# A change to a kernel

A Trainium2 kernel in Tile. Each change is traced through the code before it is run; then its result is given, and at the end why.

## The inputs

From the reference program:

~~~python
D_MODEL = 1024
BATCH = 1
SEQ = 1024
DEPTH = 2
CHUNK = 64
N_EVEN = (DEPTH + 1) // 2
N_ODD = DEPTH // 2
EPS = 1e-6
LRU_WIDTH = D_MODEL // 2
LRU_HEADS = 8
LRU_HEAD_DIM = LRU_WIDTH // LRU_HEADS
LRU_CONV = 4
LRU_C = 8.0
SCONV_WIDTH = D_MODEL // 2
SCONV_K = 3
EVEN_IN = 2 * LRU_WIDTH + 3 * SCONV_WIDTH
SPLIT_EVEN = (LRU_WIDTH, 2 * LRU_WIDTH, 2 * LRU_WIDTH + SCONV_WIDTH, 2 * LRU_WIDTH + 2 * SCONV_WIDTH)
EVEN_MIX = LRU_WIDTH + SCONV_WIDTH
POOL_WIDTH = D_MODEL // 2
POOL_WINDOWS = (2, 4, 8, 16)
POOL_GROUPS = len(POOL_WINDOWS)
POOL_GROUP = POOL_WIDTH // POOL_GROUPS
HGRN_WIDTH = D_MODEL // 2
HGRN_HEADS = 4
HGRN_DK = HGRN_WIDTH // HGRN_HEADS
HGRN_DV = HGRN_WIDTH // HGRN_HEADS
ODD_IN = POOL_WIDTH + 4 * HGRN_WIDTH
SPLIT_ODD = (POOL_WIDTH, POOL_WIDTH + HGRN_WIDTH, POOL_WIDTH + 2 * HGRN_WIDTH, POOL_WIDTH + 3 * HGRN_WIDTH)
ODD_MIX = POOL_WIDTH + HGRN_WIDTH
FFN_DIM = 256 * ((8 * D_MODEL // 3 + 255) // 256)
FFN_K = 3
~~~

The reference program's inputs, by name, type and shape:

~~~text
x: float32 [1, 1024, 1024]
g_mix: float32 [2, 1024]
g_ffn: float32 [2, 1024]
g_final: float32 [1024]
w_in_even: float32 [1, 1024, 2560]
w_out_even: float32 [1, 1024, 1024]
lru_conv_w: float32 [1, 4, 512]
lru_conv_b: float32 [1, 512]
lru_wa: float32 [1, 8, 64, 64]
lru_ba: float32 [1, 512]
lru_wi: float32 [1, 8, 64, 64]
lru_bi: float32 [1, 512]
lru_lambda: float32 [1, 512]
sconv_w: float32 [1, 3, 512]
w_in_odd: float32 [1, 1024, 2560]
w_out_odd: float32 [1, 1024, 1024]
pool_w: float32 [1, 4, 128, 128]
pool_scale: float32 [1, 512]
hgrn_lb_logits: float32 [1, 512]
hgrn_norm_g: float32 [1, 512]
ffn_w_up: float32 [2, 1024, 2816]
ffn_w_gate: float32 [2, 1024, 2816]
ffn_conv_w: float32 [2, 3, 2816]
ffn_conv_b: float32 [2, 2816]
ffn_w_down: float32 [2, 2816, 1024]
~~~

## The kernel

This version passes the check below.

~~~python
from contextlib import ExitStack, nullcontext
import numpy as np
import concourse.bass as bass
import concourse.tile as tile
from concourse import mybir
from concourse.masks import make_identity
from concourse._compat import with_exitstack
F32 = mybir.dt.float32
F32R = mybir.dt.float32r
U8 = mybir.dt.uint8
AF = mybir.ActivationFunctionType
ALU = mybir.AluOpType
P = 128
S = 1024
D = 1024
KT = D // P
FFN = 2816
NF = FFN // P
EPS = 1e-6
WIN = (2, 4, 8, 16)
LEVELS = (1, 2, 4, 8, 16, 32, 64)
CHUNKS = ((11, 11), (9, 9))
KODD = (3, 4, 5, 6, 2, 1, 0, 7)
NEVEN = tuple(t for i in range(4) for t in (i, 4 + i)) + tuple(t for i in range(4) for t in (8 + i, 16 + i, 12 + i))
ORDER = "H0 f2 g0 q1 O0 H1 q3 g1 q2 H2 f3 g2 O1 g3 H3 u2 O2 u3 P2 P3 u1 O3 P1 u0"
YAT = (3, 4, 7, 8)
_PCOLS = [
    ("g_mix", 16), ("g_ffn", 16), ("g_final", 8),
    ("lru_conv_w", 16), ("lru_conv_b", 4), ("lru_ba", 4), ("lru_bi", 4), ("lru_lambda", 4),
    ("sconv_w", 12), ("pool_scale", 4), ("hgrn_lb_logits", 4), ("hgrn_norm_g", 4),
    ("ffn_conv_w", 2 * 3 * NF), ("ffn_conv_b", 2 * NF),
]
PCOL = {}
_o = 0
for _n, _w in _PCOLS:
    PCOL[_n] = _o
    _o += _w
NPC = _o
@with_exitstack
def trunk_kernel(ctx, tc, xT, wie, wout, wio, wv, wug, wdn, wgate, wpool, params, masks, pinv, yT):
    nc = tc.nc
    cpool = ctx.enter_context(tc.tile_pool(name="cpool", bufs=1))
    rawp = ctx.enter_context(tc.tile_pool(name="rawp", bufs=3))
    whp = ctx.enter_context(tc.tile_pool(name="whp", bufs=5))
    qp = ctx.enter_context(tc.tile_pool(name="qp", bufs=41))
    pm = ctx.enter_context(tc.tile_pool(name="pm", bufs=3, space=bass.MemoryType.PSUM))
    pa = ctx.enter_context(tc.tile_pool(name="pa", bufs=2, space=bass.MemoryType.PSUM))
    dp = ctx.enter_context(tc.tile_pool(name="dp", bufs=1, space=bass.MemoryType.DRAM))
    V, A, G, T = nc.vector, nc.scalar, nc.gpsimd, nc.tensor
    prm = cpool.tile([P, NPC], F32, name="prm")
    nc.sync.dma_start(prm, params)
    def pc(name, i):
        c = PCOL[name] + i
        return prm[:, c:c + 1]
    def pcs(name, n):
        c = PCOL[name]
        return prm[:, c:c + n]
    ident = cpool.tile([P, P], F32, name="ident")
    make_identity(nc, ident)
    ones = cpool.tile([P, P], F32, name="ones")
    V.memset(ones, 1.0)
    ones_r = cpool.tile([P, P], F32R, name="ones_r")
    V.tensor_copy(ones_r, ones)
    warm = cpool.tile([P, 8], F32, name="warm")
    A.activation(warm, ones[:, :8], AF.Copy)
    wps = pa.tile([P, 4, P], F32, tag="aux", name="wps")
    for j in range(16):
        T.matmul(wps[:, j % 4, :], ones, ones, start=True, stop=True)
    V.tensor_copy(warm, wps[:, 0, :8])
    mhalf = cpool.tile([P, 8], F32, name="mhalf")
    V.memset(mhalf, -0.5)
    msk = cpool.tile([P, 15, P], U8, name="msk")
    xsp = dp.tile([D, S], F32, name="xsp")
    cnt = [0]
    def uid(s):
        cnt[0] += 1
        return f"{s}_{cnt[0]}"
    def wtile(s):
        return qp.tile([P, S], F32, tag="q", name=uid(s))
    class Halves:
        def __init__(self, s):
            self.t = [qp.tile([P, S], F32R, tag="q", name=uid(s)) for _ in range(2)]
        def __getitem__(self, key):
            p, a, c = key
            return self.t[a][p, c]
    def hltile(s):
        return Halves(s)
    def optile(s):
        return qp.tile([P, 2, 512], F32R, tag="q", name=uid(s))
    def split(dst, src, gcol=None):
        if gcol is None:
            A.activation(dst[:, 0, :], src, AF.Copy)
            V.tensor_tensor(dst[:, 1, :], src, dst[:, 0, :].bitcast(F32), ALU.subtract)
        else:
            A.activation(dst[:, 0, :], src, AF.Identity, scale=gcol)
            V.scalar_tensor_tensor(dst[:, 1, :], src, gcol, dst[:, 0, :].bitcast(F32), ALU.mult, ALU.subtract)
    def split2(dst, sl, src):
        A.activation(dst[:, 0, sl], src, AF.Copy)
        V.tensor_tensor(dst[:, 1, sl], src, dst[:, 0, sl].bitcast(F32), ALU.subtract)
    def rawtile():
        return rawp.tile([P, S], F32, tag="raw", name=uid("raw"))
    def wunit(src, cols):
        raw = rawtile()
        nc.sync.dma_start(raw[:, :cols], src)
        wt = whp.tile([P, 2, 512], F32R, tag="wh", name=uid("wh"))
        split(wt[:, :, :cols], raw[:, :cols])
        return wt
    def block(ws, rhs, parts, evac, prep=None, hooks=None, late=False):
        ps = {}
        nk = sum(parts)
        bounds = []
        k0 = 0
        for pt in parts:
            bounds.append((k0, k0 + pt))
            k0 += pt
        for bi, (k0, k1) in enumerate(bounds):
            if prep is not None:
                for k in range(k0, k1):
                    prep(k)
            for i, w in enumerate(ws):
                if k0 == 0:
                    ps[i] = pm.tile([P, 2, 512], F32, tag="ps", name=uid("ps"))
                if hooks and (bi, i) in hooks:
                    hooks[bi, i]()
                wt = wunit(w[:, k0 * P:k1 * P], (k1 - k0) * P)
                for n in range(2):
                    for k in range(k0, k1):
                        c = slice((k - k0) * P, (k - k0 + 1) * P)
                        for a, b in ((0, 0), (0, 1), (1, 0)):
                            T.matmul(ps[i][:, n, :], wt[:, a, c], rhs[k][:, b, n * 512:(n + 1) * 512],
                                     start=(k == 0 and a == 0 and b == 0), stop=(k == nk - 1 and a == 1))
                if k1 == nk and not late:
                    evac(i, ps[i].rearrange("p a b -> p (a b)"))
        if late:
            for i in range(len(ws)):
                evac(i, ps[i].rearrange("p a b -> p (a b)"))
    def stat_add(ss, i, x):
        if i == 0:
            A.activation(ss[:, :S], x[:, :S], AF.Square)
        else:
            sq = wtile("sq")
            A.activation(sq[:, :S], x[:, :S], AF.Square)
            V.tensor_tensor(ss[:, :S], ss[:, :S], sq[:, :S], ALU.add)
    def norm_cols(ss):
        ms = cpool.tile([P, 8], F32, tag="ms", bufs=2, name=uid("ms"))
        for hf in range(2):
            pt = pa.tile([P, 4, P], F32, tag="aux", name=uid("pst"))
            for j in range(4):
                c = (hf * 4 + j) * P
                T.matmul(pt[:, j, :], ss[:, c:c + P], ones, start=True, stop=True)
            V.tensor_scalar(ms[:, hf * 4:hf * 4 + 4], pt[:, :, 0], 1.0 / D, EPS, ALU.mult, ALU.add)
        rc = cpool.tile([P, 8], F32, tag="rc", bufs=2, name=uid("rc"))
        G.tensor_tensor(rc, ms, mhalf, ALU.pow)
        return rc
    def norm_bcast(rc):
        dg = wtile("dg")
        V.tensor_tensor(dg[:, :S].rearrange("p (a b) -> p a b", b=P), ident[:, None, :].broadcast_to((P, 8, P)),
                        rc[:, :, None].broadcast_to((P, 8, P)), ALU.mult)
        dh = hltile("dh")
        split(dh, dg[:, :S])
        rb = cpool.tile([P, S], F32, tag="rb", name=uid("rb"))
        for hf in range(2):
            sl = slice(hf * 512, hf * 512 + 512)
            pb = pa.tile([P, 512], F32, tag="aux", name=uid("psb"))
            for b in range(2):
                T.matmul(pb, ones_r, dh[:, b, sl], start=(b == 0), stop=(b == 1))
            A.activation(rb[:, sl], pb, AF.Copy)
        return rb
    def load_x(src, i):
        t = wtile("x")
        nc.sync.dma_start(t[:, :S], src[i * P:(i + 1) * P, :])
        return t
    def col4(s):
        return cpool.tile([P, 4], F32, name=s)
    def small_tables():
        lam = pcs("lru_lambda", 4)
        ab, nab, e, den, s1, s2, acc, cc, ncc = (col4(n) for n in
                                               ("ab", "nab", "e1", "den", "s1", "s2", "acc", "cc", "ncc"))
        ec = col4("ec")
        V.memset(ec, float(np.e))
        V.scalar_tensor_tensor(ab, lam, -1.0, lam, ALU.mult, ALU.max)
        V.tensor_scalar(nab, ab, -1.0, 0.0, ALU.mult, ALU.add)
        G.tensor_tensor(e, ec, nab, ALU.pow)
        V.tensor_scalar(den, e, 1.0, 2.0, ALU.mult, ALU.add)
        V.reciprocal(den, den)
        V.tensor_tensor(s1, e, den, ALU.mult)
        V.tensor_tensor(s2, s1, s1, ALU.mult)
        V.memset(acc, 1.0 / 17.0)
        for d in (15, 13, 11, 9, 7, 5, 3, 1):
            V.tensor_tensor(acc, acc, s2, ALU.mult)
            V.tensor_scalar(acc, acc, 1.0, 1.0 / d, ALU.mult, ALU.add)
        V.tensor_tensor(acc, acc, s1, ALU.mult)
        V.tensor_scalar(den, lam, -1.0, 0.0, ALU.mult, ALU.max)
        V.scalar_tensor_tensor(acc, acc, 2.0, den, ALU.mult, ALU.add)
        V.tensor_scalar(cc, acc, 8.0, 0.0, ALU.mult, ALU.add)
        V.tensor_scalar(ncc, acc, -8.0, 0.0, ALU.mult, ALU.add)
        lg = pcs("hgrn_lb_logits", 4)
        d0, pe, pr, lb, ol = (col4(n) for n in ("d0", "pe", "pr", "lb", "ol"))
        V.tensor_tensor(d0, lg, lg, ALU.subtract)
        A.activation(pe, d0, AF.Exp)
        V.reciprocal(pr, pe)
        V.tensor_tensor(pr, pr, pe, ALU.mult)
        V.tensor_tensor(lb, pr, pr, ALU.subtract)
        V.tensor_scalar(ol, lb, -1.0, 1.0, ALU.mult, ALU.add)
        return cc, ncc, lb, ol
    def op(ops, pr, j, src, gcol=None):
        ops[pr, j] = optile("op")
        split(ops[pr, j], src, gcol)
    def build_lo(ops, j, lo, g):
        ta = wtile("ta")
        b12, n1 = ta[:, 0:512], ta[:, 512:S]
        op(ops, 1, j, lo[:, 0:512], g)
        A.activation(b12, lo[:, 512:S], AF.Copy, scale=g)
        V.scalar_tensor_tensor(n1, lo[:, 0:512], g, b12, ALU.mult, ALU.subtract)
        op(ops, 5, j, n1, -1.0)
        return b12, n1
    def build_hi(ops, j, lo_, hi, g2):
        b12, n1 = lo_
        x21, x22 = hi[:, 0:512], hi[:, 512:S]
        tb = wtile("tb")
        t2, t3 = tb[:, 0:512], tb[:, 512:S]
        stt = V.scalar_tensor_tensor
        def s6():
            stt(t2, x22, g2, n1, ALU.mult, ALU.add)
            op(ops, 6, j, t2)
        def s3():
            op(ops, 3, j, x22, g2)
        def s7():
            stt(t3, x22, g2, b12, ALU.mult, ALU.subtract)
            op(ops, 7, j, t3)
        def s2():
            op(ops, 2, j, x21, g2)
        def s4():
            stt(t3, x21, g2, t2, ALU.mult, ALU.subtract)
            op(ops, 4, j, t3)
        return [s6, s3, s7, s2, s4]
    def quad(w1, w2, np_, ops, fin, hooks=None):
        c = np_ * P
        raws = []
        early = tc.high_priority(offset=120) if hooks else nullcontext()
        with early:
            for w in (w1, w2):
                raw = rawtile()
                nc.sync.dma_start(raw[:, :2 * c], w)
                raws += [raw[:, 0:c], raw[:, c:2 * c]]
            a11, a12, a21, a22 = raws
            sa, sb = wtile("sa"), wtile("sb")
            s1, s3, s2, s4 = sa[:, 0:c], sa[:, 512:512 + c], sb[:, 0:c], sb[:, 512:512 + c]
            G.tensor_tensor(s1, a21, a22, ALU.add)
            G.tensor_tensor(s3, a11, a21, ALU.subtract)
            G.tensor_tensor(s2, a22, s3, ALU.subtract)
            G.tensor_tensor(s4, a12, s2, ALU.subtract)
        X = pa.tile([P, 512], F32, tag="aux", name=uid("X"))
        ZY = pm.tile([P, 2, 512], F32, tag="ps", name=uid("ZY"))
        Z, Y = ZY[:, 0, :], ZY[:, 1, :]
        r1, g = wtile("r1"), wtile("g")
        def mm(pr, src, bank, first):
            if hooks and pr in hooks:
                hooks[pr]()
            with tc.high_priority(offset=60) if hooks else nullcontext():
                wt = whp.tile([P, 2, 512], F32R, tag="wh", name=uid("wh"))
                split(wt[:, :, :c], src)
            for j in range(np_):
                for a, b in ((0, 0), (0, 1), (1, 0)):
                    T.matmul(bank, wt[:, a, j * P:j * P + P], ops[pr, j][:, b, :],
                             start=(first and j == 0 and a == 0 and b == 0), stop=(j == np_ - 1 and a == 1),
                             skip_group_check=not first)
        mm(1, a11, X, True)
        A.activation(r1[:, 0:512], X, AF.Copy)
        mm(5, s1, Y, True)
        A.activation(g[:, 0:512], Y, AF.Copy)
        mm(6, s2, X, False)
        A.activation(r1[:, 512:S], X, AF.Copy)
        mm(3, s4, Y, False)
        mm(7, s3, X, False)
        V.tensor_tensor(g[:, 512:S], X, g[:, 0:512], ALU.add)
        mm(2, a12, Z, True)
        V.tensor_tensor(r1, ZY.rearrange("p a b -> p (a b)"), r1, ALU.add)
        mm(4, a22, X, False)
        fin(r1, X, g)
    class Entry:
        def __init__(self, l):
            self.l, self.n, self.x, self.lo, self.ops = l, 0, {}, {}, {}
            self.ss = wtile("ss")
            self.store = [dp.tile([P, S], F32, tag=f"xsd{l}_{n}", name=f"xsd{l}_{n}") for n in range(8)]
        def done(self, n, x):
            nc.sync.dma_start(self.store[n], x)
            self.x[n] = x
            j = n % 4
            g = pc("g_ffn", 8 * self.l + n)
            if n < 4:
                self.lo[n] = build_lo(self.ops, n, x, g)
                self.stat(x)
                return
            steps = build_hi(self.ops, j, self.lo[j], x, g)
            if j == 3:
                self.rest = steps
                return
            for st in steps:
                st()
            self.stat(x)
        def stat(self, x):
            stat_add(self.ss, self.n, x)
            self.n += 1
    def ffn(l, ops, xsd, rb, hooks, last):
        asp = [dp.tile([P, S], F32, tag=f"asp{l}_{f}", name=f"asp{l}_{f}") for f in range(NF)]
        xs = [None] * 8
        def up_gate(f):
            def fin(u, X, g):
                r = rb()
                V.tensor_tensor(u, u, r, ALU.mult)
                V.tensor_tensor(g[:, 0:512], X, r[:, 0:512], ALU.mult)
                V.tensor_tensor(g[:, 512:S], g[:, 512:S], r[:, 512:S], ALU.mult)
                c = wtile("c")
                base = (l * 3) * NF + f
                A.activation(c, u, AF.Identity, scale=pc("ffn_conv_w", base + 2 * NF))
                for d in (2, 1):
                    V.scalar_tensor_tensor(c[:, d:S], u[:, 0:S - d], pc("ffn_conv_w", base + (2 - d) * NF), c[:, d:S],
                                           ALU.mult, ALU.add)
                A.activation(c, c, AF.Gelu_apprx_tanh, bias=pc("ffn_conv_b", l * NF + f))
                V.tensor_tensor(c, c, g, ALU.mult)
                nc.sync.dma_start(asp[f], c)
            quad(wug[l, 0, f], wug[l, 1, f], 4, ops, fin, hooks if f == 0 else None)
        for f in range(NF):
            up_gate(f)
        def load(src, s):
            t = wtile(s)
            nc.sync.dma_start(t, src)
            return t
        def halves(f):
            y = hltile("a")
            split(y, load(asp[f], "al"))
            return y
        f0 = 0
        for nk in CHUNKS[l]:
            ys = [halves(f) for f in range(f0, f0 + nk)]
            cols = slice(f0 * P, (f0 + nk) * P)
            parts = [4] * (nk // 4) + ([nk % 4] if nk % 4 else [])
            for ns in ((0, 4, 1), (5,), (2,), (6,), (3,), (7,)):
                if f0 == 0:
                    for n in ns:
                        xs[n] = load(xsd[n], "x")
                def dacc(i, ps):
                    x = xs[ns[i]]
                    V.tensor_tensor(x, x, ps, ALU.add)
                block([wdn[l, n][:, cols] for n in ns], ys, parts, dacc)
            f0 += nk
        if last:
            wfin = [wdn[l, n][:, f0 * P:NF * P] for n in range(8)]
            final_down(xs, [halves(f) for f in range(f0, NF)], wfin, [down_weights(wfin, 0)])
        return xs
    def down_weights(ws, n2):
        t = hltile("wd")
        for j in range(2):
            w = ws[2 * n2 + j]
            raw = rawtile()
            nc.sync.dma_start(raw[:, :w.shape[1]], w)
            split2(t, slice(j * 512, j * 512 + w.shape[1]), raw[:, :w.shape[1]])
        return t
    def final_down(xs, ys, ws, wts):
        nk = len(ys)
        wts += [down_weights(ws, n2) for n2 in (1, 2, 3)]
        chunks = ((0, 512), (512, 256), (768, 256))
        st = {}
        def mms(ps, n, ks, sl):
            for k in ks:
                o = (n % 2) * 512 + k * P
                for a, b in ((0, 0), (0, 1), (1, 0)):
                    T.matmul(ps, wts[n // 2][:, a, o:o + P], ys[k][:, b, sl],
                             start=(k == 0 and a == 0 and b == 0), stop=(k == nk - 1 and a == 1))
        def acc(c, n, ps):
            c0, w = chunks[c]
            x = xs[n][:, c0:c0 + w]
            V.tensor_tensor(x, x, ps, ALU.add)
            if n == 0:
                st[c] = wtile("ss")
                A.activation(st[c][:, :w], x, AF.Square)
                return
            sq = wtile("sq")
            A.activation(sq[:, :w], x, AF.Square)
            if n == 7:
                st[c, "sq"] = sq
            else:
                V.tensor_tensor(st[c][:, :w], st[c][:, :w], sq[:, :w], ALU.add)
        def rstd1(c):
            nt = chunks[c][1] // P
            pt = pa.tile([P, 4, P], F32, tag="aux", name=uid("pst"))
            for j in range(nt):
                js = slice(j * P, j * P + P)
                T.matmul(pt[:, j, :], st[c][:, js], ones, start=True, stop=False)
                T.matmul(pt[:, j, :], st[c, "sq"][:, js], ones, start=False, stop=True)
            ms = cpool.tile([P, 8], F32, tag="ms", bufs=2, name=uid("ms"))
            V.tensor_scalar(ms[:, :nt], pt[:, :nt, 0], 1.0 / D, EPS, ALU.mult, ALU.add)
            rc = cpool.tile([P, 8], F32, tag="rc", bufs=2, name=uid("rc"))
            G.tensor_tensor(rc[:, :nt], ms[:, :nt], mhalf[:, :nt], ALU.pow)
            st[c, "rc"] = rc
        def rstd2(c):
            w = chunks[c][1]
            rc = st[c, "rc"]
            pb = pa.tile([P, 4, P], F32, tag="aux", name=uid("psb"))
            for j in range(w // P):
                T.matmul(pb[:, j, :], rc[:, j:j + 1].broadcast_to((P, P)), ident, start=True, stop=True)
            pb = pb.rearrange("p a b -> p (a b)")[:, :w]
            st[c, "rb"] = wtile("rb")
            A.activation(st[c, "rb"][:, :w], pb, AF.Copy)
            st[c, "ps"] = pb if c == 2 else st[c, "rb"][:, :w]
        def out(c, n0, nn):
            c0, w = chunks[c]
            y = wtile("y")
            for n in range(n0, n0 + nn):
                x = xs[n][:, c0:c0 + w]
                o = y[:, (n - n0) * w:(n - n0 + 1) * w]
                if (n // 2) % 2 == 0 or c == 2 and n < 6:
                    V.scalar_tensor_tensor(o, x, pc("g_final", n), st[c, "ps"], ALU.mult, ALU.mult)
                else:
                    A.activation(x, x, AF.Copy, scale=pc("g_final", n))
                    G.tensor_tensor(o, x, st[c, "rb"][:, :w], ALU.mult)
            nc.sync.dma_start(yT[n0 * P:(n0 + nn) * P, c0:c0 + w].rearrange("(n p) t -> p n t", p=P),
                              y[:, :nn * w].rearrange("p (n t) -> p n t", t=w))
        sl = slice(0, 512)
        pss = {}
        for n in range(6):
            if n % 2 == 0:
                pss[n // 2] = pm.tile([P, 2, 512], F32, tag="ps", name=uid("ps"))
            mms(pss[n // 2][:, n % 2, :], n, range(nk - 1), sl)
        for n in range(6):
            mms(pss[n // 2][:, n % 2, :], n, (nk - 1,), sl)
            acc(0, n, pss[n // 2][:, n % 2, :])
        for n in (6, 7):
            ps = pm.tile([P, 2, 512], F32, tag="ps", name=uid("ps"))
            mms(ps[:, 0, :], n, range(nk), sl)
            acc(0, n, ps[:, 0, :])
        for c in (1, 2):
            c0, w = chunks[c]
            for n in range(8):
                ps = pm.tile([P, 2, 512], F32, tag="ps", name=uid("ps"))
                if n == 2:
                    rstd1(c - 1)
                if n == 4:
                    rstd2(c - 1)
                mms(ps[:, 0, :w], n, range(nk), slice(c0, c0 + w))
                acc(c, n, ps[:, 0, :w])
                if c == 1 and n >= 4:
                    out(0, n - 4, 1)
                elif c == 2:
                    out(0, 4 + n, 1) if n < 4 else out(1, 2 * n - 8, 2)
        rstd1(2)
        rstd2(2)
        for n in (0, 2, 6, 4):
            out(2, n, 2)
    def out_proj(l, ys, load, entry, hooks=None):
        xs = {}
        def ev(n, ps):
            V.tensor_tensor(xs[n], xs[n], ps, ALU.add)
            entry.done(n, xs[n])
        for ns in ((0, 4, 1), (5,), (2,), (6,), (3,), (7,)):
            for n in ns:
                xs[n] = load(n)
            block([wout[l, n] for n in ns], ys, (4, 4), lambda i, ps: ev(ns[i], ps),
                  hooks=hooks if ns[0] == 0 else None)
    xs, hs = [], []
    rs, tabs = {}, {}
    def he1():
        wraw = wtile("wraw")
        nc.sync.dma_start(wraw[:, :S], wgate)
        tabs["wa"] = hltile("wa")
        split(tabs["wa"], wraw[:, :S])
        tabs["t"] = small_tables()
    def he2():
        rs["r2"] = wtile("r2")
        A.activation(rs["r2"][:, :S], rs["rb"], AF.Square)
    ys = [None] * 8
    st = {}
    def ev_xa(i, ps):
        if i == 0:
            he2()
        rb = rs["rb"]
        xa = wtile("xa")
        V.tensor_tensor(xa, ps, rb, ALU.mult)
        st["xa", i] = xa
    def xa_conv(i):
        xa = st.pop(("xa", i))
        xc = wtile("xc")
        A.activation(xc, xa, AF.Identity, scale=pc("lru_conv_w", 12 + i), bias=pc("lru_conv_b", i))
        for j in range(3):
            d = 3 - j
            V.scalar_tensor_tensor(xc[:, d:S], xa[:, 0:S - d], pc("lru_conv_w", 4 * j + i), xc[:, d:S],
                                   ALU.mult, ALU.add)
        xh = hltile("xch")
        split(xh, xc[:, :S])
        st["xc", i] = xc, xh
    def lru(i):
        xc, xh = st.pop(("xc", i))
        gates = []
        for g, bn in ((0, "lru_ba"), (1, "lru_bi")):
            gt = wtile("gate")
            for n in range(2):
                pg = pa.tile([P, 512], F32, tag="aux", name=uid("pg"))
                o = (g * 4 + i) * P
                for a, b in ((0, 0), (0, 1), (1, 0)):
                    T.matmul(pg, tabs["wa"][:, a, o:o + P], xh[:, b, n * 512:n * 512 + 512],
                             start=(a == 0 and b == 0), stop=(a == 1))
                A.activation(gt[:, n * 512:n * 512 + 512], pg, AF.Sigmoid, bias=pc(bn, i))
            gates.append(gt)
        r, ig = gates
        th = wtile("th")
        A.activation(th[:, :S], r[:, :S], AF.Tanh, scale=tabs["t"][0][:, i:i + 1])
        A.activation(r[:, :S], r[:, :S], AF.Exp, scale=tabs["t"][1][:, i:i + 1])
        V.tensor_tensor(ig[:, :S], ig[:, :S], xc[:, :S], ALU.mult)
        A.activation(xc[:, :S], r[:, :S], AF.Square)
        V.scalar_tensor_tensor(th[:, :S], xc[:, :S], 1.0, th[:, :S], ALU.add, ALU.mult)
        A.activation(th[:, :S], th[:, :S], AF.Sqrt)
        V.memset(th[:, 0:1], 1.0)
        V.tensor_tensor(ig[:, :S], ig[:, :S], th[:, :S], ALU.mult)
        V.tensor_tensor_scan(th[:, :S], r[:, :S], ig[:, :S], 0.0, ALU.mult, ALU.add)
        st["h"] = th
    def ev_ga(i, ps):
        ga = wtile("ga")
        V.tensor_tensor(ga[:, :S], ps, rs["rb"], ALU.mult)
        st["ga", i] = ga
    def ya_out(i):
        ga = st.pop(("ga", i))
        lru(i)
        A.activation(ga[:, :S], ga[:, :S], AF.Gelu_apprx_tanh)
        th = st["h"]
        V.tensor_tensor(th[:, :S], th[:, :S], ga[:, :S], ALU.mult)
        y = hltile("ya")
        split(y, th[:, :S])
        ys[i] = y
    def ev_hb(i, ps):
        t = wtile("hb")
        V.tensor_tensor(t[:, :S], ps, rs["r2"][:, :S], ALU.mult)
        st["hb"] = t
    def ev_cg(i, ps):
        t = st["hb"]
        p = wtile("p")
        V.tensor_tensor(p, ps, t, ALU.mult)
        A.activation(t, p, AF.Identity, scale=pc("sconv_w", 8 + i))
        for j in range(2):
            d = 2 - j
            V.scalar_tensor_tensor(t[:, d:S], p[:, 0:S - d], pc("sconv_w", 4 * j + i), t[:, d:S], ALU.mult, ALU.add)
        V.tensor_tensor(t[:, :S], t[:, :S], rs["rb"], ALU.mult)
    def ev_bg(i, ps):
        t = st["hb"]
        V.tensor_tensor(t[:, :S], ps, t[:, :S], ALU.mult)
        y = hltile("yb")
        split(y, t[:, :S])
        ys[4 + i] = y
    seq = []
    for i in range(4):
        seq += [(ev_xa, i), (ev_ga, i)]
    for i in range(4):
        seq += [(ev_hb, i), (ev_cg, i), (ev_bg, i)]
    seq = [(fn, i, t) for t, (fn, i) in enumerate(seq)]
    head = seq[:3]
    ss0 = wtile("ss")
    ps3 = [pm.tile([P, 2, 512], F32, tag="ps", name=uid("ps")) for _ in head]
    wts = []
    def prep(k):
        x = wtile("x")
        h = hltile("h")
        nh = 2 if k == 0 else 1
        raw = rawtile()
        wt = whp.tile([P, 2, 512], F32R, tag="wh", name=uid("wh"))
        for q in range(nh):
            sl = slice(q * S // nh, (q + 1) * S // nh)
            nc.sync.dma_start(x[:, sl], xT[k * P:(k + 1) * P, sl])
            if q == 0:
                nc.sync.dma_start(raw[:, :384].rearrange("p (t c) -> p t c", c=P),
                                  wie[0:3, :, k * P:(k + 1) * P].rearrange("t p c -> p t c"))
                A.activation(wt[:, 0, :384], raw[:, :384], AF.Copy)
            A.activation(h[:, 0, sl], x[:, sl], AF.Identity, scale=pc("g_mix", k))
            if q == 0:
                V.tensor_tensor(wt[:, 1, :384], raw[:, :384], wt[:, 0, :384].bitcast(F32), ALU.subtract)
            V.scalar_tensor_tensor(h[:, 1, sl], x[:, sl], pc("g_mix", k), h[:, 0, sl].bitcast(F32),
                                   ALU.mult, ALU.subtract)
        xs.append(x)
        hs.append(h)
        wts.append(wt)
    def head_mm(k, i):
        for n in range(2):
            for a, b in ((0, 0), (0, 1), (1, 0)):
                T.matmul(ps3[i][:, n, :], wts[k][:, a, i * P:i * P + P], hs[k][:, b, n * 512:n * 512 + 512],
                         start=(k == 0 and a == 0 and b == 0), stop=(k == KT - 1 and a == 1))
    prep(0)
    prep(1)
    for k in range(KT):
        if k + 2 < KT:
            prep(k + 2)
        for m in {5: (5, 6), 6: (7,), 7: ()}.get(k, (k,)):
            stat_add(ss0, m, xs[m])
        for i in range(3):
            if k == KT - 2 and i == 0:
                rs["rc"] = norm_cols(ss0)
            if k == KT - 1 and i == 2:
                rs["rb"] = norm_bcast(rs["rc"])
                he1()
            head_mm(k, i)
    for i in range(3):
        head[i][0](head[i][1], ps3[i].rearrange("p a b -> p (a b)"))
    xa_conv(0)
    xa_conv(1)
    cc, ncc, lb, ol = tabs["t"]
    for fn, i, t in seq[3:]:
        block([wie[t]], hs, (4, 4), lambda _, ps: fn(i, ps))
        if fn is ev_xa:
            xa_conv(i)
        if t in YAT:
            ya_out(YAT.index(t))
    def ffn_layer(l, entry, last=False):
        box = {}
        def h1():
            box["rc"] = norm_cols(entry.ss)
        def h2():
            box["rb"] = norm_bcast(box["rc"])
        s6, s3, s7, s2, s4 = entry.rest
        def last_stat():
            s7()
            entry.stat(entry.x[7])
        def cols():
            s2()
            h1()
        hooks = {5: s6, 6: s3, 3: last_stat, 7: cols, 2: s4, 4: h2}
        return ffn(l, entry.ops, entry.store, lambda: box["rb"], hooks, last)
    entry = Entry(0)
    out_proj(0, ys, lambda n: load_x(xT, n), entry)
    xs = ffn_layer(0, entry)
    def pairs(t):
        return t[:, :S].rearrange("p (c o t) -> p c o t", o=2, t=P)
    def parts(t):
        v = t.rearrange("p (c o t) -> p c o t", o=2, t=P)
        return v[:, :, 0, :], v[:, :, 1, ::-1]
    hs = []
    ss = wtile("ss")
    for i in range(KT):
        h = hltile("h")
        g = pc("g_mix", KT + i)
        for o in range(2):
            xv = parts(xs[i][:, :S])[o]
            hi, lo = (pairs(h[:, a, :])[:, :, o, :] for a in range(2))
            A.activation(hi, xv, AF.Identity, scale=g)
            V.scalar_tensor_tensor(lo, xv, g, hi.bitcast(F32), ALU.mult, ALU.subtract)
        hs.append(h)
    for i in range(KT):
        sq = ss if i == 0 else wtile("sq")
        for o in range(2):
            A.activation(pairs(sq)[:, :, o, :], parts(xs[i][:, :S])[o], AF.Square)
        if i > 0:
            V.tensor_tensor(ss[:, :S], ss[:, :S], sq[:, :S], ALU.add)
    for i in range(8):
        nc.sync.dma_start(xsp[i * P:(i + 1) * P, :], xs[i][:, :S])
    wp_sb = cpool.tile([P, 4, P], F32, tag="gw", name="wp_sb")
    nc.sync.dma_start(wp_sb, wpool)
    pinv_sb = cpool.tile([P, 4, 16], F32, name="pinv_sb")
    nc.sync.dma_start(pinv_sb, pinv)
    for j0, j1 in ((0, 8), (8, 15)):
        mf = wtile("mf")
        nc.sync.dma_start(mf[:, :(j1 - j0) * P], masks[:, j0 * P:j1 * P])
        V.tensor_copy(msk[:, j0:j1, :], mf[:, :(j1 - j0) * P].rearrange("p (a b) -> p a b", b=P))
    od = {}
    def ho1():
        od["rc"] = norm_cols(ss)
    def ho2():
        od["rb"] = norm_bcast(od["rc"])
    vt = []
    def vslice(c, hd):
        o = (c % 2) * 512 + hd * P
        return vt[c // 2][:, o:o + P]
    ys = [None] * 8
    hst = {}
    def ev_q(i, ps):
        q = wtile("q")
        rp = od["rb"].rearrange("p (c o t) -> p c o t", o=2, t=P)
        pp = ps.rearrange("p (c o t) -> p c o t", o=2, t=P)
        for o in range(2):
            V.tensor_tensor(pairs(q)[:, :, 1 - o, :], pp[:, :, o, :], rp[:, :, o, :], ALU.mult)
        hst[i, "q"] = q
    def ev_f(i, ps):
        z = wtile("fz")
        V.tensor_tensor(z[:, :S], ps, od["rb"], ALU.mult)
        f = wtile("f")
        A.activation(f[:, :S], z[:, :S], AF.Sigmoid)
        A.activation(z[:, :S], z[:, :S], AF.Sigmoid, scale=-1.0)
        V.tensor_scalar(f[:, :S], f[:, :S], ol[:, i:i + 1], lb[:, i:i + 1], ALU.mult, ALU.add)
        V.tensor_scalar(z[:, :S], z[:, :S], ol[:, i:i + 1], 0.0, ALU.mult, ALU.add)
        hst[i, "f"] = f
        hst[i, "k"] = z
    def ev_g(i, ps):
        g = wtile("g")
        V.tensor_tensor(g[:, :S], ps, od["rb"], ALU.mult)
        sg = wtile("sg")
        A.activation(sg[:, :S], g[:, :S], AF.Sigmoid)
        V.scalar_tensor_tensor(g[:, :S], g[:, :S], pc("hgrn_norm_g", i), sg[:, :S], ALU.mult, ALU.mult)
        hst[i, "g"] = g
    def hgrn(hd):
        q, f, kl = (hst.pop((hd, n)) for n in "qfk")
        qr = wtile("qr")
        qp, fp, rp, kp = pairs(q), pairs(f), pairs(qr), pairs(kl)
        for o in range(2):
            V.tensor_tensor(rp[:, :, 1 - o, :], qp[:, :, 1 - o, :], fp[:, :, o, :], ALU.mult)
        at = wtile("at")
        ap = pairs(at)
        G.memset(at[:, :S], 0.0)
        def tile_of(t, c, odd_first=False):
            c = c ^ 1 if odd_first else c
            return t[:, c * P:c * P + P]
        for hf in range(2):
            pl = pa.tile([P, 4, P], F32, tag="aux", name=uid("pl"))
            for j in range(4):
                c = hf * 4 + j
                T.matmul(pl[:, j, :], tile_of(kl, c), tile_of(q, c, True), start=True, stop=True)
            dst = at[:, hf * 512:hf * 512 + 512].rearrange("p (a b) -> p a b", b=P)
            V.copy_predicated(dst, msk[:, 14, None, :].broadcast_to((P, 4, P)), pl)
        ft = wtile("ft")
        mt = wtile("mt")
        fcur = f[:, :S]
        off = 0
        def halves(x, h):
            return x.rearrange("p c (b z i) -> p c b z i", z=2, i=h)
        for li, h in enumerate(LEVELS):
            nt = P // h
            m = mt[:, (li % 2) * 512:(li % 2) * 512 + 512].rearrange("p (c t) -> p c t", t=P)
            m5 = halves(m, h)
            k5 = [halves(kp[:, :, o, :], h) for o in range(2)]
            r5 = [halves(rp[:, :, 1 - o, :], h) for o in range(2)]
            f5 = fcur.rearrange("p (c o b z) -> p c o b z", c=4, o=2, z=2)
            for o in range(2):
                V.tensor_copy(m5[:, :, :, o, :], k5[o][:, :, :, o, :])
            pl = pa.tile([P, 4, P], F32, tag="aux", name=uid("pl"))
            for c in range(4):
                r = qr[:, c * 2 * P:(c + 1) * 2 * P]
                r = bass.AP(tensor=r.tensor, offset=r.offset,
                            ap=[list(r.ap[0]), [2 * h, nt // 2], [h + P, 2], [1, h]])
                T.matmul(pl[:, c, :], m[:, c, :], r, start=True, stop=True)
            for o in range(2):
                V.copy_predicated(ap[:, :, o, :], msk[:, 2 * li + o, None, :].broadcast_to((P, 4, P)), pl)
                fb = [f5[:, :, o, :, z, None].broadcast_to((P, 4, nt // 2, h)) for z in range(2)]
                x = r5[o][:, :, :, 1 - o, :]
                V.tensor_tensor(x, x, fb[o], ALU.mult)
                x = k5[o][:, :, :, o, :]
                V.tensor_tensor(x, x, fb[1 - o], ALU.mult)
            nb = S // (2 * h)
            f2 = fcur.rearrange("p (b two) -> p b two", two=2)
            fn = ft[:, off:off + nb]
            V.tensor_tensor(fn, f2[:, :, 0], f2[:, :, 1], ALU.mult)
            fcur = fn
            off += nb
        ktr = wtile("ktr")
        for hf in range(2):
            pl = pa.tile([P, 4, P], F32, tag="aux", name=uid("pk"))
            for j in range(4):
                c = slice((hf * 4 + j) * P, (hf * 4 + j + 1) * P)
                T.transpose(pl[:, j, :], kl[:, c], ident)
            A.activation(ktr[:, hf * 512:hf * 512 + 512], pl.rearrange("p a b -> p (a b)"), AF.Copy)
        sst = wtile("sst")
        for hf in range(2):
            pl = pa.tile([P, 4, P], F32, tag="aux", name=uid("pu"))
            js = range(4) if hf == 0 else range(3)
            for j in js:
                c = hf * 4 + j
                T.matmul(pl[:, j, :], ktr[:, c * P:c * P + P], vslice(c, hd), start=True, stop=True)
            for j in js:
                c = hf * 4 + j
                dst = sst[:, (c + 1) * P:(c + 2) * P] if c < 7 else None
                if c == 0:
                    A.activation(dst, pl[:, j, :], AF.Copy)
                else:
                    V.scalar_tensor_tensor(dst, sst[:, c * P:c * P + P], fcur[:, c:c + 1], pl[:, j, :],
                                           ALU.mult, ALU.add)
        o = wtile("o")
        sq = wtile("sqo")
        for hf in range(2):
            po = pa.tile([P, 4, P], F32, tag="aux", name=uid("po"))
            for j in range(4):
                c = hf * 4 + j
                T.matmul(po[:, j, :], at[:, c * P:c * P + P], vslice(c, hd), start=True, stop=(c == 0))
                if c > 0:
                    T.matmul(po[:, j, :], tile_of(qr, c, True), sst[:, c * P:c * P + P], start=False, stop=True)
            A.activation(o[:, hf * 512:hf * 512 + 512], po.rearrange("p a b -> p (a b)"), AF.Copy)
        A.activation(sq[:, :S], o[:, :S], AF.Square)
        ms = cpool.tile([P, 8], F32, tag="ms", bufs=2, name=uid("ms"))
        V.tensor_reduce(ms, sq[:, :S].rearrange("p (a b) -> p a b", b=P), mybir.AxisListType.X, ALU.add)
        V.tensor_scalar(ms, ms, 1.0 / P, EPS, ALU.mult, ALU.add)
        rr = cpool.tile([P, 8], F32, tag="rr", bufs=2, name=uid("rr"))
        G.tensor_tensor(rr, ms, mhalf, ALU.pow)
        o3 = o[:, :S].rearrange("p (a b) -> p a b", b=P)
        V.tensor_tensor(o3, o3, rr[:, :, None].broadcast_to((P, 8, P)), ALU.mult)
        hst[hd, "o"] = o
    def hgrn_out(hd):
        o, g = hst.pop((hd, "o")), hst.pop((hd, "g"))
        ydt = wtile("ydt")
        for hf in range(2):
            po = pa.tile([P, 4, P], F32, tag="aux", name=uid("pt"))
            for j in range(4):
                c = hf * 4 + j
                T.transpose(po[:, j, :], o[:, c * P:c * P + P], ident)
            gp = g[:, hf * 512:hf * 512 + 512].rearrange("p (c o t) -> p c o t", o=2, t=P)
            po = po.rearrange("p (c o) t -> p c o t", o=2)
            dp_ = parts(ydt[:, hf * 512:hf * 512 + 512])
            for o2 in range(2):
                V.tensor_tensor(dp_[o2], po[:, :, o2, :], gp[:, :, o2, :], ALU.mult)
        y = hltile("yd")
        split(y, ydt[:, :S])
        ys[KODD.index(4 + hd)] = y
    def ev_u(i, ps):
        win = WIN[i]
        u = wtile("pu")
        rp = od["rb"].rearrange("p (c o t) -> p c o t", o=2, t=P)
        pp = ps.rearrange("p (c o t) -> p c o t", o=2, t=P)
        for o in range(2):
            V.tensor_tensor(parts(u[:, :S])[o], pp[:, :, o, :], rp[:, :, o, :], ALU.mult)
        cur = u
        d = 1
        while d < win:
            nx = wtile("pl")
            V.tensor_copy(nx[:, :d], cur[:, :d])
            V.tensor_tensor(nx[:, d:S], cur[:, d:S], cur[:, 0:S - d], ALU.add)
            cur = nx
            d *= 2
        V.tensor_tensor(cur[:, :16], cur[:, :16], pinv_sb[:, i, :], ALU.mult)
        V.scalar_tensor_tensor(cur[:, 16:S], cur[:, 16:S], 1.0 / win, u[:, 16:S], ALU.mult, ALU.subtract)
        V.tensor_tensor(cur[:, :16], cur[:, :16], u[:, :16], ALU.subtract)
        hst["pool", i] = cur
    def pool_mm(i):
        cur = hst.pop(("pool", i))
        y = hltile("yc")
        for n in range(2):
            sl = slice(n * 512, n * 512 + 512)
            pg = pa.tile([P, 512], F32, tag="aux", name=uid("pp"))
            T.matmul(pg, wp_sb[:, i, :], cur[:, sl], start=True, stop=True)
            A.activation(y[:, 0, sl], pg, AF.Copy, scale=pc("pool_scale", i))
            V.scalar_tensor_tensor(y[:, 1, sl], pg, pc("pool_scale", i), y[:, 0, sl].bitcast(F32),
                                   ALU.mult, ALU.subtract)
        ys[KODD.index(i)] = y
    def run(fn, i, t):
        block([wio[t]], hs, (4, 4), lambda _, ps: fn(i, ps))
    head = ((ev_f, 0, 8), (ev_q, 0, 4), (ev_f, 1, 9))
    block([wio[t] for _, _, t in head], hs, (4, 4), lambda i, ps: head[i][0](head[i][1], ps),
          hooks={(0, 2): ho1, (1, 1): ho2}, late=True)
    wvh = []
    for k2 in range(4):
        t = hltile("wv")
        for j in range(2):
            raw = rawtile()
            nc.sync.dma_start(raw[:, :512], wv[:, 2 * k2 + j, :])
            split2(t, slice(j * 512, j * 512 + 512), raw[:, :512])
        wvh.append(t)
    vt += [wtile("v") for _ in range(4)]
    pv = {}
    for tts in ((0, 1, 2), (3,)):
        for k0, k1 in ((0, 4), (4, 8)):
            for t2 in tts:
                if k0 == 0:
                    pv[t2] = pm.tile([P, 2, 512], F32, tag="ps", name=uid("ps"))
                for q in range(2):
                    tsl = slice((2 * t2 + q) * P, (2 * t2 + q + 1) * P)
                    for k in range(k0, k1):
                        for a, b in ((0, 0), (0, 1), (1, 0)):
                            T.matmul(pv[t2][:, q, :], hs[k][:, a, tsl],
                                     wvh[k // 2][:, b, (k % 2) * 512:(k % 2) * 512 + 512],
                                     start=(k == 0 and a == 0 and b == 0), stop=(k == 7 and a == 1))
                if k1 == 8:
                    for q in range(2):
                        A.activation(vt[t2][:, q * 512:q * 512 + 512], pv[t2][:, q, :], AF.Copy,
                                     scale=od["rc"][:, 2 * t2 + q:2 * t2 + q + 1])
    step = {"q": lambda i: run(ev_q, i, 4 + i), "f": lambda i: run(ev_f, i, 8 + i), "g": lambda i: run(ev_g, i, 12 + i),
            "u": lambda i: run(ev_u, i, i), "H": hgrn, "O": hgrn_out, "P": pool_mm}
    for w in ORDER.split():
        step[w[0]](int(w[1]))
    entry = Entry(1)
    out_proj(1, ys, lambda n: load_x(xsp, n), entry, {(0, 2): lambda: pool_mm(0)})
    ffn_layer(1, entry, True)
def _layout(inp):
    a = {k: np.asarray(v) for k, v in inp.items()}
    f = np.float32
    def tiles(w):
        k, n = w.shape
        return np.ascontiguousarray(w.reshape(k // P, P, n // P, P).transpose(2, 1, 0, 3)).reshape(n // P, P, k)
    out = {}
    out["xT"] = np.ascontiguousarray(a["x"][0].T)
    out["wie"] = tiles(a["w_in_even"][0])[list(NEVEN)]
    out["wout"] = np.stack([tiles(a["w_out_even"][0]),
                            tiles(a["w_out_odd"][0].reshape(KT, P, D)[list(KODD)].reshape(D, D))])
    wo = a["w_in_odd"][0]
    out["wio"] = tiles(np.concatenate([wo[:, :1536], wo[:, 2048:]], axis=1))
    out["wv"] = np.ascontiguousarray(wo[:, 1536:2048].reshape(KT, P, 512).transpose(1, 0, 2))
    out["wug"] = np.stack([np.stack([tiles(a["ffn_w_up"][l]), tiles(a["ffn_w_gate"][l])]) for l in range(2)])
    out["wdn"] = np.stack([tiles(a["ffn_w_down"][l]) for l in range(2)])
    g = np.zeros((P, 2, 4, P), f)
    for gi, nm in enumerate(("lru_wa", "lru_wi")):
        w = a[nm][0]
        for h in range(8):
            o = (h % 2) * 64
            g[o:o + 64, gi, h // 2, o:o + 64] = w[h]
    out["wgate"] = g.reshape(P, 8 * P)
    out["wpool"] = np.ascontiguousarray(a["pool_w"][0].transpose(1, 0, 2))
    cols = [a[n].reshape(-1, P).T for n, _ in _PCOLS]
    out["params"] = np.ascontiguousarray(np.concatenate(cols, axis=1))
    s = np.arange(P)[:, None]
    t = np.arange(P)[None, :]
    m = np.zeros((P, 15, P), f)
    for li, h in enumerate(LEVELS):
        m[:, 2 * li] = (s // (2 * h) == t // (2 * h)) & ((s // h) % 2 == 0) & ((t // h) % 2 == 1)
        m[:, 2 * li + 1] = m[:, 2 * li].T
    m[:, 14] = s == t
    out["masks"] = m.reshape(P, 15 * P)
    pi = np.zeros((P, 4, 16), f)
    for i, w in enumerate(WIN):
        pi[:, i] = (f(1.0) / np.minimum(np.arange(1, 17), w).astype(f))[None]
    out["pinv"] = pi
    return out
_INS = ["xT", "wie", "wout", "wio", "wv", "wug", "wdn", "wgate", "wpool", "params", "masks", "pinv"]
def kernel(**inputs):
    import concourse.bacc as _bacc
    from concourse.bass_utils import run_bass_kernel_spmd as _run
    lay = _layout(inputs)
    nc = _bacc.Bacc("TRN2", target_bir_lowering=False, num_devices=1)
    arrays, args = {}, []
    for name in _INS:
        a = lay[name]
        arrays[f"in_{name}_dram"] = a
        args.append(nc.dram_tensor(f"in_{name}_dram", a.shape, mybir.dt.from_np(a.dtype), kind="ExternalInput").ap())
    args.append(nc.dram_tensor("out_0_dram", (D, S), F32, kind="ExternalOutput").ap())
    with tile.TileContext(nc) as tc:
        trunk_kernel(tc, *args)
    r = _run(nc, [arrays], core_ids=[0])
    return np.ascontiguousarray(r.results[0]["out_0_dram"].T)[None]
~~~

## The check

Each version is built for the chip and then run in the instruction-level simulator with its race detector on. The run must end, and the outputs must be finite and agree with the reference within bounds. A version can fail by a data race, a semaphore race, a deadlock, NaN or inf, wrong values, a read of memory that it has not written, or a refusal by the build. The simulator fills memory that was never written with NaN and refuses most reads of bytes that still belong to an earlier tile. Tile gives a tile its slot at its first write; tiles of one tag take their slots in the order in which the code first writes them, while other ready work may be reordered; a deadlock over slots is found when the kernel is built.

## Change 1, to the kernel above

~~~diff
--- before.py
+++ after.py
@@ -40,9 +40,10 @@
 def trunk_kernel(ctx, tc, xT, wie, wout, wio, wv, wug, wdn, wgate, wpool, params, masks, pinv, yT):
     nc = tc.nc
     cpool = ctx.enter_context(tc.tile_pool(name="cpool", bufs=1))
-    rawp = ctx.enter_context(tc.tile_pool(name="rawp", bufs=3))
+    rawp = ctx.enter_context(tc.tile_pool(name="rawp", bufs=6))
     whp = ctx.enter_context(tc.tile_pool(name="whp", bufs=5))
-    qp = ctx.enter_context(tc.tile_pool(name="qp", bufs=41))
+    hp = ctx.enter_context(tc.tile_pool(name="hp", bufs=26))
+    wp = ctx.enter_context(tc.tile_pool(name="wp", bufs=15))
     pm = ctx.enter_context(tc.tile_pool(name="pm", bufs=3, space=bass.MemoryType.PSUM))
     pa = ctx.enter_context(tc.tile_pool(name="pa", bufs=2, space=bass.MemoryType.PSUM))
     dp = ctx.enter_context(tc.tile_pool(name="dp", bufs=1, space=bass.MemoryType.DRAM))
@@ -76,17 +77,20 @@
         cnt[0] += 1
         return f"{s}_{cnt[0]}"
     def wtile(s):
-        return qp.tile([P, S], F32, tag="q", name=uid(s))
+        return wp.tile([P, S], F32, tag="w", name=uid(s))
     class Halves:
         def __init__(self, s):
-            self.t = [qp.tile([P, S], F32R, tag="q", name=uid(s)) for _ in range(2)]
+            self.t = [hp.tile([P, S], F32R, tag="h", name=uid(s)) for _ in range(2)]
         def __getitem__(self, key):
             p, a, c = key
             return self.t[a][p, c]
     def hltile(s):
         return Halves(s)
-    def optile(s):
-        return qp.tile([P, 2, 512], F32R, tag="q", name=uid(s))
+    class Pair(Halves):
+        def __init__(self, *t):
+            self.t = t
+    def optile(s, pool, tag):
+        return pool.tile([P, 2, 512], F32R, tag=tag, name=uid(s))
     def split(dst, src, gcol=None):
         if gcol is None:
             A.activation(dst[:, 0, :], src, AF.Copy)
@@ -98,7 +102,7 @@
         A.activation(dst[:, 0, sl], src, AF.Copy)
         V.tensor_tensor(dst[:, 1, sl], src, dst[:, 0, sl].bitcast(F32), ALU.subtract)
     def rawtile():
-        return rawp.tile([P, S], F32, tag="raw", name=uid("raw"))
+        return rawp.tile([P, 512], F32, tag="raw", name=uid("raw"))
     def wunit(src, cols):
         raw = rawtile()
         nc.sync.dma_start(raw[:, :cols], src)
@@ -204,7 +208,7 @@
         V.tensor_scalar(ol, lb, -1.0, 1.0, ALU.mult, ALU.add)
         return cc, ncc, lb, ol
     def op(ops, pr, j, src, gcol=None):
-        ops[pr, j] = optile("op")
+        ops[pr, j] = optile("op", *((wp, "w") if pr in (2, 4) and j == 3 else (hp, "h")))
         split(ops[pr, j], src, gcol)
     def build_lo(ops, j, lo, g):
         ta = wtile("ta")
@@ -234,15 +238,15 @@
             stt(t3, x21, g2, t2, ALU.mult, ALU.subtract)
             op(ops, 4, j, t3)
         return [s6, s3, s7, s2, s4]
-    def quad(w1, w2, np_, ops, fin, hooks=None):
+    def quad(w1, w2, np_, ops, fin, hooks=None, freed=None):
         c = np_ * P
         raws = []
-        early = tc.high_priority(offset=120) if hooks else nullcontext()
+        early = nullcontext() if hooks else nullcontext()
         with early:
             for w in (w1, w2):
-                raw = rawtile()
-                nc.sync.dma_start(raw[:, :2 * c], w)
-                raws += [raw[:, 0:c], raw[:, c:2 * c]]
+                for q in range(2):
+                    raws.append(rawtile()[:, 0:c])
+                    nc.sync.dma_start(raws[-1], w[:, q * c:(q + 1) * c])
             a11, a12, a21, a22 = raws
             sa, sb = wtile("sa"), wtile("sb")
             s1, s3, s2, s4 = sa[:, 0:c], sa[:, 512:512 + c], sb[:, 0:c], sb[:, 512:512 + c]
@@ -257,7 +261,7 @@
         def mm(pr, src, bank, first):
             if hooks and pr in hooks:
                 hooks[pr]()
-            with tc.high_priority(offset=60) if hooks else nullcontext():
+            with nullcontext() if hooks else nullcontext():
                 wt = whp.tile([P, 2, 512], F32R, tag="wh", name=uid("wh"))
                 split(wt[:, :, :c], src)
             for j in range(np_):
@@ -265,6 +269,8 @@
                     T.matmul(bank, wt[:, a, j * P:j * P + P], ops[pr, j][:, b, :],
                              start=(first and j == 0 and a == 0 and b == 0), stop=(j == np_ - 1 and a == 1),
                              skip_group_check=not first)
+            if freed and pr != 4:
+                freed()
         mm(1, a11, X, True)
         A.activation(r1[:, 0:512], X, AF.Copy)
         mm(5, s1, Y, True)
@@ -320,20 +326,26 @@
                 A.activation(c, c, AF.Gelu_apprx_tanh, bias=pc("ffn_conv_b", l * NF + f))
                 V.tensor_tensor(c, c, g, ALU.mult)
                 nc.sync.dma_start(asp[f], c)
-            quad(wug[l, 0, f], wug[l, 1, f], 4, ops, fin, hooks if f == 0 else None)
-        for f in range(NF):
-            up_gate(f)
+            quad(wug[l, 0, f], wug[l, 1, f], 4, ops, fin, hooks if f == 0 else None,
+                 (lambda: first.append(halves(len(first)))) if f == NF - 1 else None)
         def load(src, s):
             t = wtile(s)
             nc.sync.dma_start(t, src)
             return t
         def halves(f):
-            y = hltile("a")
-            split(y, load(asp[f], "al"))
-            return y
+            al = hp.tile([P, S], F32, tag="h", name=uid("al"))
+            nc.gpsimd.dma_start(al, asp[f])
+            hi = hp.tile([P, S], F32R, tag="h", name=uid("a"))
+            A.activation(hi, al, AF.Copy)
+            V.tensor_tensor(al.bitcast(F32R), al, hi.bitcast(F32), ALU.subtract)
+            return Pair(hi, al.bitcast(F32R))
+        first = []
+        for f in range(NF):
+            up_gate(f)
         f0 = 0
         for nk in CHUNKS[l]:
-            ys = [halves(f) for f in range(f0, f0 + nk)]
+            ys = first + [halves(f) for f in range(f0 + len(first), f0 + nk)]
+            first = []
             cols = slice(f0 * P, (f0 + nk) * P)
             parts = [4] * (nk // 4) + ([nk % 4] if nk % 4 else [])
             for ns in ((0, 4, 1), (5,), (2,), (6,), (3,), (7,)):
~~~

### Trace

1. The hunks in order.
- Pools: `rawp` goes from 3 to 6 buffers. `qp` (41 slots, one tag `q`) becomes `hp` (26, tag `h`) and `wp` (15, tag `w`).
- `wtile` draws from `wp`, `Halves` from `hp`. `Pair` is new. `optile` takes a pool and a tag.
- `rawtile` shrinks from 1024 to 512 columns.
- `op` puts pairs (2,3) and (4,3) in `wp`, every other pair in `hp`.
- `quad` loads four half tiles instead of two whole ones, drops both priority blocks, and gains `freed`, called after every product except `pr == 4`.
- `ffn`: the last `f` calls `halves` through `freed`. `halves` loads `al` into an `h` slot by a GpSimd DMA, and writes the residual over `al`. The first chunk reuses `first`.

2. Space. Before: 3×4 KiB raw + 41×4 KiB = 176 KiB. After: 6×2 + 26×4 + 15×4 = 176 KiB. `whp` and `cpool` do not move. Closed: the total is unchanged.

3. Does every raw slice fit 512 columns? `wunit` takes at most 4×128 = 512. `prep` uses 384 and the `wv` load 512. `down_weights` on the last layer takes (22 − 18)×128 = 512. In `quad`, c = 512, and `w[:, q * c:(q + 1) * c]` covers 0:512 and 512:1024, so `a11, a12, a21, a22` keep their order. Four raws per quad fit 6 slots. Closed.

4. `op` and `Pair` names. `optile("op", wp, "w")` and `optile("op", hp, "h")` keep shape [P, 2, 512]. `Pair(hi, al.bitcast(F32R))` is indexed by `self.t[a][p, c]`, so half 0 is the rounded value and half 1 the residual. The residual reads `al` after `hi` was made from it and writes the same elements with the same 4-byte size, element for element. `first` and `halves` are defined before the loop `for f in range(NF)` runs the lambda that names them. Closed.

5. Slots of `h` in the even mixer. `hs` holds 8×2 = 16 and `wa` 2. At t = 6 there are `ya` 0 and 1 (4) and `xch` 2 and 3 (4): 26. At t = 10, `wa` is gone, and `hs` 16 + `ya` 8 + `yb` 0 (2) make 26. At t = 13 `yb` 1 would need 28. Does this lock? `yb` 1 waits for `hs`, whose last readers are the matmuls of block t = 19. Blocks 14 to 19 read `hs`, weights and PSUM, and need no later `h` tile. The waiting `hb` tiles cost `w` slots only: `r2`, three `hb` and one `p`, well below 15. Then the first part of block 19 frees `hs[0..3]`, 8 slots, for the 6 tiles wanted. Closed: a stall, not a cycle.

6. `out_proj(0)`. `ys` holds 16, leaving 10 for operands. Products n = 0, 4 and 1 take 2 + 5 + 2 = 9, and the first of n = 5 the tenth. The rest wait for `ys`, freed by the matmuls of n = 7. Meanwhile `w` must hold `ss`, `x5`, `tb1`, `x2`, `ta2`, `x6`, `tb2`, `x3`, `ta3`, `x7` = 10, plus one `sq`: 11 of 15. The n = 7 block can therefore run, and frees `ys`. Closed.

7. `ffn(0)`, f = 0: how many operand tiles are live? There are 7 pairs × 4 = 28. Pairs 1 and 5 come from `build_lo` (8 tiles). Pairs 6, 3, 7, 2 and 4 for j = 0, 1, 2 come from `build_hi` (15). For j = 3 the hooks make them: `hooks = {5: s6, 6: s3, 3: last_stat, 7: cols, 2: s4, 4: h2}`. So (6,3), (3,3) and (7,3) go to `h`, while (2,3) and (4,3) go to `w`. The `h` total is 8 + 15 + 3 = 26, exactly the pool.

8. Is any of the 26 released before the up/gate loop ends? `quad` reads `ops[pr, j]` in all 22 trips. A tile's release depends on all its accessors, so `ops[1, j]` ends at `mm(1, ...)` of f = 21 and the others later still. All 26 stay held from the last hook operand of f = 0 until f = 21.

9. Does anything in f = 0 still want an `h` slot after that? The product order is 1, 5, 6, 3, 7, 2, 4. Before product 4 the hook `h2` runs `box["rb"] = norm_bcast(box["rc"])`. The diff does not touch `norm_bcast`; it holds `dh = hltile("dh")` and `split(dh, dg[:, :S])`. `Halves` now draws two tiles from `hp`, so 26 + 2 = 28 against 26. In the old pool 28 operands plus 2 left 11 of 41 slots. Here `dh` gets no slot until f = 21 has run product 1.

10. Can f = 21 be reached without `dh`? `dh` feeds `T.matmul(pb, ones_r, dh[:, b, sl], ...)`, `pb` feeds `rb`, and `fin` starts with `r = rb()` and `V.tensor_tensor(u, u, r, ALU.mult)`. X of f = 0 is an `aux` tile read by `V.tensor_tensor(g[:, 0:512], X, r[:, 0:512], ALU.mult)`, so it holds one of two `aux` slots. The two `pb` tiles are first written, in code order, before the X of f = 1. As tiles of one tag are first written in code order, X of f = 1 waits behind `pb`, which waits for `dh`. Product 1 of f = 1 therefore never starts, and no operand is released.

11. Could reordering break the cycle? `dh` needs an `h` slot; every holder is an operand whose last reader is in f = 21; f = 1 needs its `aux` slot after `pb`; `pb` needs `dh`. Each edge is a data or slot dependency fixed by the code, and moving other ready work removes none. Also `w` would run out: each unfinished trip keeps `r1` and `g`, so 15 slots cannot carry 21 of them. The cycle stands on every schedule.

12. Remaining places. `freed` on f = 21 takes two `h` tiles per call after a product frees four (three for pair 2), enough by count, but it comes later than the lock. `asp[f]` is written by a sync DMA and read by a GpSimd DMA. The Trainium skill says only the completion semaphore orders two such DMAs; Tile tracks the dependence on the DRAM tile and emits that wait. The removed priority blocks change timing only.

13. Weighing. Space, raw widths, names and the early stalls close. The one fault is certain: 26 operands fill `hp` while `dh` needs two more before any can be released. Slots are assigned while the build schedules, so the cycle should be found there, as a deadlock rather than a lack of space: the pools themselves fit. The forecast is a deadlock in the first feed-forward layer.

Verdict before the run: it deadlocks (chance of passing: 4 in 100).

### Result

The version deadlocked.

~~~text
DeadlockException: Deadlock detected!
Tile raw_363_2701 (needed by I-2702, InstDMACopy from kernel.py::249) is waiting for a slot of tag 'raw' of pool 'rawp' (bufs=6); all of that tag's slots are held by raw_343_2559, raw_344_2561, raw_345_2563, raw_346_2565, raw_361_2697, raw_362_2699.
Tile dh_336_2521 (needed by I-2523, InstActivation from kernel.py::96) is waiting for a slot of tag 'h' of pool 'hp' (bufs=26); all of that tag's slots are held by op_239_1859, op_240_1864, op_244_1901, op_245_1904, op_246_1908, op_247_1911, op_248_1915, op_253_1953, op_254_1958, op_263_2029, op_264_2032, op_265_2036, op_266_2039, op_267_2043, op_276_2113, op_277_2118, op_286_2189, op_287_2192, op_288_2196, op_289_2199, op_290_2203, op_299_2273, op_300_2278, op_320_2405, op_322_2424, op_324_2444.
If the tiles on a line above must be live at the same time, raise bufs= for their tag or give some of them another tag.
  line 936, in kernel: with tile.TileContext(nc) as tc:
~~~

## Trying a fix

Steps 7 to 11 found it: the 26 holders of `h` are the `op` tiles, and `dh_336_2521` is the `norm_bcast` tile. `raw_363_2701` of f = 2 merely waits behind f = 1. A repair can take `dh` out of `hp`; `whp` slots turn over quickly.

~~~diff
--- before.py
+++ after.py
@@ -161,12 +161,12 @@
         V.tensor_tensor(dg[:, :S].rearrange("p (a b) -> p a b", b=P), ident[:, None, :].broadcast_to((P, 8, P)),
                         rc[:, :, None].broadcast_to((P, 8, P)), ALU.mult)
-        dh = hltile("dh")
-        split(dh, dg[:, :S])
         rb = cpool.tile([P, S], F32, tag="rb", name=uid("rb"))
         for hf in range(2):
             sl = slice(hf * 512, hf * 512 + 512)
+            dh = whp.tile([P, 2, 512], F32R, tag="wh", name=uid("dh"))
+            split(dh, dg[:, sl])
             pb = pa.tile([P, 512], F32, tag="aux", name=uid("psb"))
             for b in range(2):
-                T.matmul(pb, ones_r, dh[:, b, sl], start=(b == 0), stop=(b == 1))
+                T.matmul(pb, ones_r, dh[:, b, :], start=(b == 0), stop=(b == 1))
             A.activation(rb[:, sl], pb, AF.Copy)
         return rb
~~~

Each 512-column half now takes one of five `wh` slots, whose earlier tiles are released by matmuls that do not need `rb`. `hp` then holds exactly its 26 operands, values are unchanged, and no space is added. The remaining risk is a later deadlock that this one hid: the odd mixer comes to about 14 of 15 `w` slots, and `final_down` is also near that limit. Both counts appear to fit, so a pass is likely. Chance of passing: 83 in 100.

The patched version passed the check.

The run confirms that moving `dh` to `whp` cures the fault; it was not run on a chip. The split into `hp` and `wp` stays whole. The patch gives up to two of the five `wh` slots to `dh` each time `norm_bcast` runs. It is called at three places in the code and runs four times, since `h2` runs once in each feed-forward layer. The forecast's `w` counts were not tested singly.

## Why change 1 failed

A slot returns only after its tile's last access. This comes from Tile's release order; the message gives only the holders. A temporary that must be written before those accesses can run therefore cannot take its slot from a tag once their tiles fill all of that tag's slots. Before the change `qp` had 41 slots for everything, so 28 operands plus the two tiles of `dh` left 11 slots for the other tiles.

On a chip. The build stops while the instructions are being ordered, so no program exists and nothing reaches a chip.

The trace in hindsight. The forecast was right. Step 9 decided it, with steps 8 and 10 closing the cycle, and the message bears them out. The result of change 1 left the `asp` reload and the `freed` calls of step 12 untested, since they lie after the stop. The patched version passed with both in place, so neither they nor the later slot counts hid a second fault. The waiting raw tile was not forecast, but it follows from the same stall.

To carry over. When one shared tile pool is split by tag, count for each new pool the tiles held across a whole loop, then add the most temporaries live at one time, including those in helpers the diff leaves alone, among the ones that must be made before the first of the held tiles can be released.
